# A change to a kernel

A Trainium2 kernel in raw Bass for eight cores. Each change is traced through the code before it is run; then its result is given, and at the end why.

## The inputs

From the reference program:

~~~python
D_MODEL = 1024
BATCH = 1
SEQ = 1024
DEPTH = 2
DEC_BATCH = 8
DEC_SEQ = 4
PAST_LEN = 2048
PAGE_SIZE = 128
D_MIX = D_MODEL
D_A = D_MIX // 2
HEAD_A = 64
N_HEADS_A = D_A // HEAD_A
LORA_W = 64
LORA_A = 64
LORA_G = 128
D_A_PROJ = 3 * D_A + LORA_W + LORA_A + LORA_G
SPLITS_A = (D_A, 2 * D_A, 3 * D_A, 3 * D_A + LORA_W, 3 * D_A + LORA_W + LORA_A)
D_B = D_MIX - D_A
S5_GROUP = 16
N_GROUPS_B = D_B // S5_GROUP
S5_STATE = 64
D_IN_AB = D_A_PROJ + D_B
HEAD_C = 128
HALF_C = HEAD_C // 2
N_HEADS_C = D_MIX // HEAD_C
SCALE_C = HALF_C ** -0.5
Q_BLOCK = 128
D_FF = 4 * D_MODEL
RMS_EPS = 1e-6
GN_EPS = 64e-5
DECAY_SCALE = math.exp(-0.5)
LAMBDA_INIT = 0.8 - 0.6 * math.exp(-0.3 * 1)
NEG_INF = -1e30
F32 = jnp.float32
kernel_name = 'hybrid_rwkv7_s5_diffattn_decoder_step'
~~~

The reference program's inputs, by name, type and shape, before any split over the cores:

~~~text
x_prompt: float32 [1, 1024, 1024]
x_sample: float32 [8, 4, 1024]
state_shift: float32 [8, 1792]
state_wkv: float32 [8, 8, 64, 64]
state_ssm_re: float32 [8, 32, 64]
state_ssm_im: float32 [8, 32, 64]
cache_k: float32 [160, 128, 8, 128]
cache_v: float32 [160, 128, 8, 128]
page_table: int32 [8, 16]
c_prompt: float32 [1, 1024]
c_sample: float32 [8, 1024]
norm_mix: float32 [2, 1024]
norm_mlp: float32 [2, 1024]
norm_f: float32 [1024]
w_ada: float32 [2, 1024, 6144]
b_ada: float32 [2, 6144]
w_out: float32 [2, 1024, 1024]
w_up: float32 [2, 1024, 4096]
w_down: float32 [2, 4096, 1024]
w_in_ab: float32 [1024, 2304]
rwkv_mu: float32 [1792]
rwkv_w0: float32 [512]
rwkv_w_up: float32 [64, 512]
rwkv_a0: float32 [512]
rwkv_a_up: float32 [64, 512]
rwkv_g_up: float32 [128, 512]
rwkv_k_k: float32 [512]
rwkv_k_a: float32 [512]
rwkv_r_k: float32 [8, 64]
rwkv_lnx_w: float32 [512]
rwkv_lnx_b: float32 [512]
s5_lam_re: float32 [32, 64]
s5_lam_im: float32 [32, 64]
s5_log_dt: float32 [32]
s5_b_re: float32 [32, 64, 16]
s5_b_im: float32 [32, 64, 16]
s5_c_re: float32 [32, 16, 64]
s5_c_im: float32 [32, 16, 64]
s5_d: float32 [32, 16]
s5_w_glu: float32 [512, 512]
s5_b_glu: float32 [512]
diff_w_qkv: float32 [1024, 3072]
diff_lq1: float32 [64]
diff_lk1: float32 [64]
diff_lq2: float32 [64]
diff_lk2: float32 [64]
diff_subln: float32 [128]
~~~

## The kernel

This version passes the check below. Parts that the changes do not touch are left out, as marked.

~~~python
import math
from contextlib import ExitStack
import numpy as np
import concourse.bass as bass
from concourse import mybir
F32 = mybir.dt.float32
I32 = mybir.dt.int32
F32R = mybir.dt.float32r
ALU = mybir.AluOpType
ACT = mybir.ActivationFunctionType
AX = mybir.AxisListType
P = 128
# ... lines 13 to 27 left out
C64 = 64
# ... lines 29 to 35 left out
EPS, GN_EPS = 1e-6, 64e-5
# ... lines 37 to 94 left out
    before = [i for i in range(n) if slot_of(i) == slot_of(n)]
# ... lines 96 to 123 left out
KIND = {step: kind for kind, steps in {
# ... lines 125 to 131 left out
    "post": "mean_sum centered qo_sq var_sum var_read gn_std qn_used gate_sum mix_tile",
# ... lines 133 to 163 left out
    def when(self, *step):
        if self.known is None:
            return self.sem("first_build"), 1
        name, value = self.known[step]
        return self.sem(name), value
# ... lines 169 to 196 left out
N_ALL = N_PAIR * N_TILE
N_POST = 6
# ... lines 199 to 201 left out
def slots():
    for s in range(-TILE_LAG, TILE_LAG * (N_ALL - 1) + N_STAGE + N_POST):
# ... lines 204 to 208 left out
        post = (g, t) if 0 <= g < N_ALL and t < N_POST else None
        step = s - SAMPLE_FIRST if 0 <= s - SAMPLE_FIRST < SAMPLE_STEPS else None
        yield s, old, new, prep, post, step
# ... lines 212 to 215 left out
        steps = [("z", j + 1, *divmod(i, KT)) for i in range(3 * len(CHUNKS) * KT)]
# ... lines 217 to 227 left out
    bank, before, last, u = {}, {}, {6: None, 7: None}, 0
# ... lines 229 to 249 left out
class Memory:
    def __init__(self, nc, ctx):
# ... lines 252 to 288 left out
        self.core = sb("core_sb", [P, 1 + CORES])
# ... lines 290 to 293 left out
        self.eps = sb("eps", [P, 4])
        self.banks = ctx.enter_context(nc.psum_tensor("banks", [P, 8, 512], F32))
# ... lines 296 to 311 left out
        self.S, self.S1 = r.take(C64), r.take(C64)
# ... lines 313 to 329 left out
        self.RN, self.KN, self.SQo, self.RV = (r.take(P) for _ in range(4))
# ... lines 331 to 444 left out
    sig, when = led.sig, led.when
# ... lines 446 to 475 left out
def gpsimd_program(nc, block, led, m, a, o):
    sig, when = led.sig, led.when
    @block.gpsimd
    def _(pool):
# ... lines 480 to 515 left out
        do(nc.gpsimd.memset(m.eps[:, 0:1], EPS))
        do(nc.gpsimd.memset(m.eps[:, 1:2], GN_EPS))
        do(nc.gpsimd.memset(m.eps[:, 2:3], LN_SCALE / 2), ("masks",))
# ... lines 519 to 586 left out
def tensor_program(nc, block, led, m):
    sig, when = led.sig, led.when
    banks = m.banks
    @block.tensor
    def _(pe):
# ... lines 592 to 758 left out
        for s, old, new, prep, post, step in slots():
# ... lines 760 to 762 left out
            tensor_rwkv_around(pe, led, m, mm, s % TILE_LAG, prep, post)
# ... lines 764 to 930 left out
    sig, when = led.sig, led.when
    j, _, cols = place(g)
    banks, p = m.banks, g % 2
# ... lines 934 to 939 left out
    def cell(bank, ch, i, n=1):
# ... lines 941 to 985 left out
    elif stage == S_F:
        pe.wait_ge(*when("d8_added", g))
        pe.wait_ge(*when("d8_copied", g))
        pe.wait_ge(*when("tm_ready", g))
        for h, u in enumerate(us):
            for ch, cs in enumerate(HALF):
                mm(cell(b, ch, 2 + h), PW[cs, 0, u, :], FF[cs, u, :])
            for ch, cs in enumerate(HALF):
                last = mm(cell(c, ch, h), m.G4[cs, p, h, A_KK, :], TM[cs, p, 2, HALF[h]])
        last.then_inc(*sig("pe", ("f4p", g)))
    elif stage in (S_L1, S_M1):
        lv = int(stage == S_M1)
        pe.wait_ge(*when("f_level", g, lv))
        if stage == S_L1 and g:
            pe.wait_ge(*when("o_read", g - 1, 0))
        for h, u in enumerate(us):
            for ch, cs in enumerate(HALF):
                mm(cell(a, ch, h), FF[cs, u, :], m.eye[cs, :])
            for ch, cs in enumerate(HALF):
                last = mm(cell(b, ch, h), m.G3[cs, p, h, 1 + lv, :], FF[cs, u, :])
        last.then_inc(*sig("pe", ("level_p1", g, lv)))
    elif stage in (S_L2, S_M2):
        lv = int(stage == S_M2)
        pe.wait_ge(*when("level_copied", g, lv))
        pe.wait_ge(*when("level_copied_t", g, lv))
        for h, u in enumerate(us):
            for ch, cs in enumerate(HALF):
                last = mm(cell(b, ch, 2 + h), FT[cs, u, :], PW[cs, 0, u, :])
        last.then_inc(*sig("pe", ("level_p2", g, lv)))
    elif stage == S_XY:
        pe.wait_ge(*when("f_level", g, 2))
        pe.wait_ge(*when("rhs_ready", g))
        for h, u in enumerate(us):
            for ch, cs in enumerate(HALF):
                last = mm(cell(c, ch, 2 * h, 2), FF[cs, u, :], m.RHS[cs, p, h, :, :])
        last.then_inc(*sig("pe", ("xy", g)))
    elif stage == S_ZQ:
        pe.wait_ge(*when("xy_copied", g))
        X, Y = XY[:, p, 0, :, :], XY[:, p, 1, :, :]
        def each(i, lhs, rhs, start=True, stop=True):
            for h, ch in units:
                cs = HALF[ch]
                ins = mm(cell((b, c)[ch], h, i), lhs(cs, h), rhs(cs, h), start, stop)
            return ins
        def gram(i):
            return lambda cs, h: m.G4[cs, p, h, i, :]
        def turned(i):
            return lambda cs, h: TM[cs, p, i, HALF[h]]
        each(0, lambda cs, h: X[cs, h, :], gram(A_RB))
        each(1, turned(2), gram(A_RK), True, False)
        each(1, lambda cs, h: Y[cs, h, :], gram(A_RB), False, True)
        each(2, lambda cs, h: X[cs, h, :], turned(1))
        each(3, turned(0), turned(2), True, False)
        each(3, turned(1), lambda cs, h: Y[cs, h, :], False, True).then_inc(*sig("pe", ("zq", g)))
    else:
        ch = stage - S_C0
        bank, k = (a, b)[ch], g % N_TILE
        if ch == 0:
            pe.wait_ge(*when("zt_ready", g))
            pe.wait_ge(*when("q_copied", g))
            if g + 1 < N_ALL:
                pe.wait_ge(*when("tm_ready", g + 1))
        pe.wait_ge(*when("state", j, 2 * k + ch))
        for hs in HALF:
            mm(banks[hs, bank, C64:P], m.QTD[hs, 2 * p + ch, 1, :], m.S[hs, :])
        for hs in HALF:
            last = mm(banks[hs, bank, 0:C64], m.S[hs, :], m.ZTt[hs, p, 64 * ch:64 * ch + 64])
        last.then_inc(*sig("pe", ("state_new", g, ch)))
def tensor_rwkv_around(pe, led, m, mm, i, prep, post):
    sig, when = led.sig, led.when
    around, g, q = m.banks[:, 5, :], prep and prep[0], post and post[0]
    def sums(at, lhs, rhs, step):
        mm(around[:, at * P:at * P + P], lhs, rhs).then_inc(*sig("pe", step))
    if i == 1:
        if post:
            pe.wait_ge(*when("qo_sq", q))
            sums(1, m.bd1[:, :], m.SQo, ("var_sum", q))
        if prep:
            if g:
                pe.wait_ge(*when("bon", g - 1))
            pe.wait_ge(*when("prep_sq", g))
            sums(0, m.bd1[:, :], m.SQ, ("kk_sum", g))
    elif i == 3:
        if post:
            pe.wait_ge(*when("var_read", q))
        if prep:
            pe.wait_ge(*when("kk_clamped", g))
            sums(2, m.bd1[:, :], m.RK, ("bonus_sum", g))
        if post:
            j, _, cols = place(q)
            sums(3, m.lorw[:, 1, j * P:j * P + P], m.sgd[:, cols], ("gate_sum", q))
    elif i == TILE_LAG - 1 and post:
        pe.wait_ge(*when("rw_free", q))
        sums(0, m.bd1[:, :], m.QO[:, q % 2, :], ("mean_sum", q))
def tensor_few(pe, led, m, mm, tr, step):
    sig, when = led.sig, led.when
    bank = m.banks[:, 7, :]
    rows = m.banks[0:N16, 7, :]
    halves = (slice(0, C64), slice(C64, P))
    A_KK, A_RK, D_T, A_RB = range(4)
    units = [(j, h, hs) for j in range(N_PAIR) for h, hs in enumerate(halves)]
    if step == 1:
        pe.wait_ge(*when(*unit_free(LAST_ON[7])))
        pe.wait_ge(*when("few_lc"))
        pe.wait_ge(*when("s0_in"))
        mm(bank[:, 0:N16], m.bd1[:, :], m.few_sq)
        mm(bank[:, N16:2 * N16], m.bd1[:, :], m.few_rk)
        for j in range(N_PAIR):
            last = tr(bank[:, 64 + j * C64:64 + j * C64 + C64], m.SOUT[:, 1, j * P:j * P + P])
        last.then_inc(*sig("pe", ("few_sums",)))
    elif step == 5:
        pe.wait_ge(*when("few_ready"))
        for i, src in enumerate((m.few_kb[:, 0, :], m.few_kb[:, 1, :], None, m.few_kr[:, 0, :])):
            last = tr(rows[:, i * P:i * P + P], m.few_v if src is None else src)
        last.then_inc(*sig("pe", ("few_turned",)))
    elif step == 7:
        pe.wait_ge(*when("few_copied"))
        for h in range(2):
            for i in range(2):
                mm(rows[:, h * 80 + 32 * i:h * 80 + 32 * i + 32].rearrange("p (i t) -> p i t", i=2), m.few_kah[:, h, i, :], m.few_kr)
            last = mm(rows[:, h * 80 + 64:h * 80 + 80], m.few_kr[:, 0, :], m.few_kah[:, h, 1, :])
        last.then_inc(*sig("pe", ("few_grams",)))
    elif step == 9:
        pe.wait_ge(*when("few_masked"))
        for h in range(2):
            mm(rows[:, h * N16:h * N16 + N16], m.fewG[:, h, D_T, :], m.fewG3[:, h, :])
            last = mm(rows[:, 64 + h * C64:64 + h * C64 + C64], m.fewG[:, h, A_KK, :], m.fewM[:, 2, halves[h]])
        last.then_inc(*sig("pe", ("few_d2",)))
    elif step == 11:
        pe.wait_ge(*when("few_d2_copied"))
        for h in range(2):
            last = mm(rows[:, h * N16:h * N16 + N16], m.few_pw[:, h, :], m.few_ff[:, h, :])
        last.then_inc(*sig("pe", ("few_d4",)))
    elif step == 13:
        pe.wait_ge(*when("few_f"))
        for h in range(2):
            last = mm(rows[:, h * P:h * P + P], m.few_ff[:, h, :], m.fewRHS[:, h, :, :])
        last.then_inc(*sig("pe", ("few_xy",)))
    elif step == 15:
        pe.wait_ge(*when("few_xy_copied"))
        zz, qq = (bank[:, 32 * i:32 * i + 32].rearrange("p (h t) -> p h t", h=2) for i in range(2))
        mm(zz, m.fewXY[:, 0, :, :], m.fewG[:, :, A_RB, :])
        mm(qq, m.fewM[:, 2, :], m.fewG[:, :, A_RK, :], True, False)
        mm(qq, m.fewXY[:, 1, :, :], m.fewG[:, :, A_RB, :], False, True)
        for j, h, hs in units:
            last = mm(bank[hs, 64 + j * C64:64 + j * C64 + C64], m.fewXY[:, 0, h, :], m.fewKB[:, 1, j, hs])
        last.then_inc(*sig("pe", ("few_zq",)))
    elif step == 17:
        pe.wait_ge(*when("few_zq_copied"))
        for j, h, hs in units:
            out = bank[hs, j * C64:j * C64 + C64]
            mm(out, m.fewKB[:, 0, j, hs], m.fewM[:, 2, hs], True, False)
            mm(out, m.fewKB[:, 1, j, hs], m.fewXY[:, 1, h, :], False, True)
        for j, h, hs in units:
            last = mm(bank[hs, 256 + j * TS:256 + j * TS + TS], m.few_s[hs, j, :], m.few_zt[hs, j * TS:j * TS + TS])
        last.then_inc(*sig("pe", ("few_du",)))
    elif step == 19:
        pe.wait_ge(*when("few_du_copied"))
        for j, h, hs in units:
            mm(bank[hs, j * C64:j * C64 + C64], m.few_tt[hs, j, :], m.few_s[hs, j, :])
        mm(bank[:, 256:256 + N16], m.bd1[:, :], m.few_qo).then_inc(*sig("pe", ("few_state",)))
    elif step == 21:
        pe.wait_ge(*when("few_square"))
        mm(bank[:, 0:N16], m.bd1[:, :], m.few_sq)
        for j in range(N_PAIR):
            last = mm(bank[:, N16 + j * TS:N16 + j * TS + TS], m.lorw[:, 1, j * P:j * P + P], m.sgd[:, TP:T])
        last.then_inc(*sig("pe", ("few_var",)))
    elif step == 24:
# ... lines 1154 to 1158 left out
    sig, when = led.sig, led.when
    banks = m.banks
# ... lines 1161 to 1251 left out
    sig, when = led.sig, led.when
    banks = m.banks
# ... lines 1254 to 1320 left out
def vector_program(nc, block, led, m):
    sig, when = led.sig, led.when
    banks, v = m.banks, nc.vector
    vec = m.vec
    @block.vector
    def _(ve):
# ... lines 1327 to 1332 left out
        def ts(out, x, s1, o1, s2=None, o2=None, steps=()):
            do(v.tensor_scalar(out, x, s1, None, o1) if o2 is None else v.tensor_scalar(out, x, s1, s2, o1, o2), *steps)
        def stt(out, x, s, y, o1, o2, *steps):
# ... lines 1336 to 1345 left out
        V_ = dict(ve=ve, do=do, tt=tt, ts=ts, stt=stt, cp=cp, red=red)
# ... lines 1347 to 1429 left out
        def z_mixed(n, c, bank, *steps):
# ... lines 1431 to 1433 left out
            def add(t, cnt, src, *done):
                stt(Z[:, t:t + cnt], src, mu, Z[:, t:t + cnt], ALU.mult, ALU.add, *done)
# ... lines 1436 to 1456 left out
        for s, old, new, prep, post, step in slots():
            for tile in (old, new):
                if tile:
                    vector_rwkv_stage(led, m, V_, *tile)
            if prep:
                vector_rwkv_prep(led, m, V_, *prep)
            if post:
                vector_rwkv_post(led, m, V_, *post)
            if step is not None:
                vector_few(led, m, V_, step)
            fill(late)
            late = PLAN.get(s, ())
        vector_s5(nc, led, m, V_)
# ... lines 1470 to 1482 left out
        def residual_tile(k, gate):
# ... lines 1484 to 1487 left out
            stt(two, banks[:, s:s + 2, 0:CH], gate[:, 0:1], two, ALU.mult, ALU.add)
            stt(x[:, 2 * CH:TP], banks[:, s + 2, 0:TAIL], gate[:, 0:1], x[:, 2 * CH:TP], ALU.mult, ALU.add)
            return n, x[:, TP:T], banks[:, s + 2, TAIL:TAIL + NS], gate[:, 1:2]
        def residual(n, x, ps, gate, *steps):
            stt(x, ps, gate, x, ALU.mult, ALU.add, ("set_free", n), *steps)
# ... lines 1493 to 1539 left out
        def own_rows(dst, block, n, *steps):
            ts(dst, block(0), m.core[:, 1:2], ALU.mult)
            for c in range(1, n):
                stt(dst, block(c), m.core[:, 1 + c:2 + c], dst, ALU.mult, ALU.add, *(steps if c == n - 1 else []))
# ... lines 1544 to 1564 left out
        for s in range(H_C + 1):
# ... lines 1566 to 1572 left out
            if s >= 1:
# ... lines 1574 to 1578 left out
                stt(P0, P1, st[:, 8:9], P0, ALU.mult, ALU.add, ("probs", s - 1))
        vector_sample_attention(nc, led, m, V_)
# ... lines 1581 to 1586 left out
        stt(m.oo, m.oo, m.st[:, 0, 0:1], m.ro, ALU.mult, ALU.mult, ("o_normed",))
# ... lines 1588 to 1619 left out
def masked_grams(m, tt, stt, p, full, single, g):
# ... lines 1621 to 1624 left out
    stt(F, m.G4[:, p, :, 2, :], -1.0, mid(m.eye, 2), ALU.mult, ALU.add, ("f_first", g))
def vector_rwkv_stage(led, m, V_, g, stage):
    ve, do, tt, ts, stt, cp = (V_[x] for x in ("ve", "do", "tt", "ts", "stt", "cp"))
    when, banks, p = led.when, m.banks, g % 2
    j, k, _ = place(g)
    a, b, c = 4, 2 * p, 2 * p + 1
    KR1, QO = m.KR[:, g % 3, 1, :], m.QO[:, p, :]
    us = slice(2 * p, 2 * p + 2)
    F, PW = m.FF[:, us, :], m.PW
    def cells(bank, first=0):
        return banks[:, bank, first * C64:first * C64 + P].rearrange("p (u t) -> p u t", t=C64)
    if stage == S_TM:
        ve.wait_ge(*when("grams", g))
        masked_grams(m, tt, stt, p, banks[:, b:c + 1, 0:256].rearrange("p h (i t) -> p h i t", t=C64),
                     banks[:, b:c + 1, 256:256 + C64], g)
    elif stage == S_D2:
        ve.wait_ge(*when("d2", g))
        cp(PW[:, 0, us, :], cells(b), ("d2_copied", g))
    elif stage == S_D4:
        ve.wait_ge(*when("d4", g))
        tt(F, F, cells(b, 2), ALU.add)
        cp(PW[:, 0, us, :], cells(b), ("d4_copied", g))
    elif stage == S_D8:
        ve.wait_ge(*when("d8", g))
        tt(F, F, cells(b, 2), ALU.add, ("d8_added", g))
    elif stage == S_F:
        ve.wait_ge(*when("f4p", g))
        tt(F, F, cells(b, 2), ALU.add, ("f_level", g, 0))
    elif stage in (S_L1, S_M1):
        lv = int(stage == S_M1)
        ve.wait_ge(*when("level_p1", g, lv))
        cp(PW[:, 0, us, :], cells(b), ("level_copied", g, lv))
    elif stage in (S_L2, S_M2):
        lv = int(stage == S_M2)
        ve.wait_ge(*when("level_p2", g, lv))
        tt(F, F, cells(b, 2), ALU.subtract, ("f_level", g, lv + 1))
    elif stage == S_ZQ:
        ve.wait_ge(*when("zq", g))
        tt(m.ZTt[:, p, 0:C64], KR1[:, 0:C64], banks[:, b, 0:C64], ALU.add, ("zt_first", g))
        ve.wait_ge(*when("q_first", g))
        tt(m.ZTt[:, p, C64:P], KR1[:, C64:P], banks[:, c, 0:C64], ALU.add, ("zt_ready", g))
    elif stage in (S_C0, S_C1):
        ch = stage - S_C0
        q, bank = 2 * k + ch, (a, b)[ch]
        Q, _, D = (m.QTD[:, 2 * p + ch, i, :] for i in range(3))
        if ch == 0:
            ve.wait_ge(*when("q_copied", g))
        stt(m.S1, m.S, m.E1[:, g % 3, ch, C64:C64 + 1], D, ALU.mult, ALU.add)
        ve.wait_ge(*when("state_new", g, ch))
        if q == 2 * N_TILE - 1:
            tt(m.SF[:, j, :], m.S1, banks[:, bank, C64:P], ALU.add)
            do(m.nc_vector.memset(m.S, 0.0), ("state", j + 1, 0))
        else:
            tt(m.S, m.S1, banks[:, bank, C64:P], ALU.add, ("state", j, q + 1))
        tt(QO[:, ch * C64:ch * C64 + C64], banks[:, bank, 0:C64], Q, ALU.add, ("o_read", g, ch), *([("rw_free", g)] if ch else []))
def vector_rwkv_prep(led, m, V_, g, r):
    ve, do, tt, ts, stt, cp = (V_[x] for x in ("ve", "do", "tt", "ts", "stt", "cp"))
    when, around, p, M = led.when, m.banks[:, 5, :], g % 2, ALU.mult
    j, k, cols = place(g)
    Zr, Zk, Zv = (m.Z[:, j % 2, i, cols] for i in range(3))
    KA, KB, KR, E1 = m.KA[:, p, :, :], m.KB[:, p, :, :], m.KR[:, g % 3, :, :], m.E1[:, g % 3, :, :]
    def chunks(ap):
        return ap.rearrange("p (c t) -> p c t", c=2)
    if r == 0:
        if k == 0:
            ve.wait_ge(*when("lw_ready", j))
        do(m.nc_vector.tensor_tensor_scan(m.Lc, m.rowm, m.LWA[:, 0, j, cols], 0.0, M, ALU.add), ("prep_lc", g))
    elif r == 1:
        ve.wait_ge(*when("prep_am", g))
        tt(KA[:, 0, :], m.Am, Zk, M)
        stt(m.RK, Zr, m.vec("rwkv_r_k", j), KA[:, 0, :], M, M, ("rk_ready", g))
    elif r == 2:
        ve.wait_ge(*when("kk_sum", g))
        ts(m.RN, around[:, 0:P], KK_MIN, ALU.max, steps=[("kk_clamped", g)])
        ve.wait_ge(*when("e_l", g))
        tt(chunks(KR[:, 1, :]), chunks(Zr), E1[:, :, 1:C64 + 1], M)
    elif r == 4:
        ve.wait_ge(*when("kk_norm", g))
        stt(m.KN, Zk, m.vec("rwkv_k_k", j), m.RN, M, M)
        tt(KA[:, 1, :], m.KN, m.LWA[:, 1, j, cols], M)
        tt(chunks(KR[:, 0, :]), chunks(m.KN), E1[:, :, 0:C64], M)
        ve.wait_ge(*when("bonus_sum", g))
        tt(m.BON[:, g % 4, :], around[:, 2 * P:3 * P], Zv, M, ("bon", g))
    elif r == 5:
        tt(KA, KA, mid(m.E2, 2), M)
        tt(KB.rearrange("p i (c t) -> p i c t", c=2), KA.rearrange("p i (c t) -> p i c t", c=2),
           E1[:, :, C64:C64 + 1].unsqueeze(1).to_broadcast([P, 2, 2, C64]), M, ("prep_done", g))
def vector_rwkv_post(led, m, V_, g, t):
    ve, tt, stt = (V_[x] for x in ("ve", "tt", "stt"))
    when, around, QO = led.when, m.banks[:, 5, :], m.QO[:, g % 2, :]
    j, _, cols = place(g)
    if t == 1:
        ve.wait_ge(*when("mean_sum", g))
        stt(QO, around[:, 0:P], -1.0 / C64, QO, ALU.mult, ALU.add, ("centered", g))
    elif t == 5:
        ve.wait_ge(*when("gn_std", g))
        tt(QO, QO, m.RV, ALU.mult, ("qn_used", g))
        stt(QO, QO, m.vec("rwkv_lnx_w", j), m.BON[:, g % 4, :], ALU.mult, ALU.add)
        ve.wait_ge(*when("gate_sum", g))
        stt(m.mT[:, j, cols], QO, m.vec("rwkv_lnx_b", j), around[:, 3 * P:4 * P], ALU.add, ALU.mult, ("mix_tile", g),
            *([("rwkv_done",)] if g == N_ALL - 1 else []))
def vector_few(led, m, V_, step):
    ve, do, tt, ts, stt, cp = (V_[x] for x in ("ve", "do", "tt", "ts", "stt", "cp"))
    when, M, A = led.when, ALU.mult, ALU.add
    bank, rows = m.banks[:, 7, :], m.banks[0:N16, 7, :]
    halves = (slice(0, C64), slice(C64, P))
    def z(i):
        return m.fewZ[:, :, i, :]
    def four(ap):
        return ap.rearrange("p (j t) -> p j t", j=N_PAIR)
    def per_pair(name):
        r = VEC[name][0]
        return rep(m.vecT[:, r:r + N_PAIR], TS)
    LW, LA = m.LWA[:, 0, :, TP:T], m.LWA[:, 1, :, TP:T]
    E1 = m.few_e1
    if step == 0:
        cp(four(m.few_e2), LW)
        do(m.nc_vector.tensor_tensor_scan(m.few_lc, m.few_row, m.few_e2, 0.0, M, A))
        tt(four(m.few_kn), z(1), per_pair("rwkv_k_k"), M)
        tt(m.few_sq, m.few_kn, m.few_kn, M)
        ts(four(m.few_rn), LA, -1.0, A)
        tt(four(m.few_rn), four(m.few_rn), per_pair("rwkv_k_a"), M)
        stt(four(m.few_ka[:, 0, :]), four(m.few_rn), 1.0, z(1), A, M)
        tt(four(m.few_rk), z(0), four(m.few_ka[:, 0, :]), M)
        tt(four(m.few_rk), four(m.few_rk), per_pair("rwkv_r_k"), M)
        cp(four(m.few_v), z(2), ("few_lc",))
    elif step == 2:
        ve.wait_ge(*when("few_sums"))
        ts(m.few_rn, bank[:, 0:N16], KK_MIN, ALU.max, steps=[("few_clamped",)])
        tt(m.few_bon, bank[:, N16:2 * N16], m.few_v, M)
        cp(m.few_s, bank[:, 64:64 + N_PAIR * C64].rearrange("p (j v) -> p j v", j=N_PAIR))
    elif step == 4:
        ve.wait_ge(*when("few_norm"))
        tt(m.few_kn, m.few_kn, m.few_rn, M)
        tt(four(m.few_kr[:, 0, :]), four(m.few_kn), E1[:, :, 0:TS], M)
        tt(four(m.few_kr[:, 1, :]), z(0), E1[:, :, 1:TS + 1], M)
        tt(four(m.few_ka[:, 1, :]), four(m.few_kn), LA, M)
        tt(m.few_ka, m.few_ka, mid(m.few_e2, 2), M)
        wc = E1[:, :, TS:TS + 1].unsqueeze(1).to_broadcast([P, 2, N_PAIR, TS])
        tt(m.few_kb.rearrange("p i (j t) -> p i j t", j=N_PAIR), m.few_ka.rearrange("p i (j t) -> p i j t", j=N_PAIR), wc, M)
        for h in range(2):
            ts(m.few_kah[:, h, :, :], m.few_ka, m.half[:, h:h + 1], M, steps=[("few_ready",)] if h else ())
    elif step == 6:
        ve.wait_ge(*when("few_turned"))
        cp(m.fewM, rows.rearrange("p (i c) -> p i c", i=4), ("few_copied",))
        cp(m.fewRHS[:, :, 0, :], m.fewM[:, 3, :].rearrange("p (h v) -> p h v", h=2))
        rows_of = m.few_rows.unsqueeze(2).to_broadcast([N16, N_PAIR, P])
        for i in range(2):
            tt(m.fewKB[:, i, :, :], mid(m.fewM[:, i, :], N_PAIR), rows_of, M)
    elif step == 8:
        ve.wait_ge(*when("few_grams"))
        full = rows[:, 0:160].rearrange("p (h x) -> p h x", h=2)
        tt(m.fewG, full[:, :, 0:64].rearrange("p h (i t) -> p h i t", i=4),
           m.msk4[:, 0:4, :].unsqueeze(1).to_broadcast([N16, 2, 4, N16]), M)
        tt(m.fewG3, full[:, :, 64:80], mid(m.msk4[:, 4, :], 2), M)
        stt(m.few_ff, m.fewG[:, :, 2, :], -1.0, mid(m.ident[0:N16, 0:N16], 2), M, A, ("few_masked",))
    elif step == 10:
        ve.wait_ge(*when("few_d2"))
        cp(m.few_pw, rows[:, 0:2 * N16].rearrange("p (h t) -> p h t", h=2))
        cp(m.fewRHS[:, :, 1, :], rows[:, 64:64 + P].rearrange("p (h v) -> p h v", h=2), ("few_d2_copied",))
    elif step == 12:
        ve.wait_ge(*when("few_d4"))
        tt(m.few_ff, m.few_ff, rows[:, 0:2 * N16].rearrange("p (h t) -> p h t", h=2), A, ("few_f",))
    elif step == 14:
        ve.wait_ge(*when("few_xy"))
        ts(m.fewXY, rows[:, 0:256].rearrange("p (h i v) -> p i h v", h=2, i=2), -1.0, M, steps=[("few_xy_copied",)])
    elif step == 16:
        ve.wait_ge(*when("few_zq"))
        for h, hs in enumerate(halves):
            tt(m.few_zt[hs, :], m.few_kr[hs, 1, :], bank[hs, h * N16:h * N16 + N16], A)
            cp(m.few_qt[hs, :], bank[hs, 32 + h * N16:32 + h * N16 + N16])
        cp(m.few_tt, bank[:, 64:64 + N_PAIR * C64].rearrange("p (j v) -> p j v", j=N_PAIR), ("few_zq_copied",))
    elif step == 18:
        tt(m.few_s1, m.few_s, E1[:, :, TS:TS + 1].to_broadcast([P, N_PAIR, C64]), M)
        ve.wait_ge(*when("few_du"))
        tt(m.few_s1, m.few_s1, bank[:, 0:N_PAIR * C64].rearrange("p (j v) -> p j v", j=N_PAIR), A)
        tt(m.few_qo, bank[:, 256:256 + N16], m.few_qt, A, ("few_du_copied",))
    elif step == 20:
        ve.wait_ge(*when("few_state"))
        tt(m.few_s1, m.few_s1, bank[:, 0:N_PAIR * C64].rearrange("p (j v) -> p j v", j=N_PAIR), A)
        stt(m.few_qo, bank[:, 256:256 + N16], -1.0 / C64, m.few_qo, M, A)
# ... lines 1806 to 1816 left out
def vector_s5(nc, led, m, V_):
    when = led.when
    ve, do, tt, ts, stt, cp = (V_[x] for x in ("ve", "do", "tt", "ts", "stt", "cp"))
    banks, v = m.banks, nc.vector
    A, S, M = ALU.add, ALU.subtract, ALU.mult
# ... lines 1822 to 1837 left out
    stt(TH, W2, -TWO_PI_HI, TH, M, A)
    stt(TH, W2, -TWO_PI_LO, TH, M, A)
# ... lines 1840 to 1897 left out
    for R, I in ((m.EC, m.ES), (m.FC, m.FS)):
# ... lines 1899 to 1958 left out
    for q in range(4):
# ... lines 1960 to 1963 left out
        for gg in range(8):
            g = 8 * q + gg
            stt(m.Tm[:, gg, :], m.ident[:, :], DC[:, g:g + 1], banks[:, 4 + gg // 4, (gg % 4) * P:(gg % 4) * P + P], M, A,
# ... lines 1967 to 1996 left out
def vector_sample_attention(nc, led, m, V_):
    when = led.when
    ve, do, tt, ts, stt, cp, red = (V_[x] for x in ("ve", "do", "tt", "ts", "stt", "cp", "red"))
    banks, v, ident = m.banks, nc.vector, m.ident
# ... lines 2001 to 2065 left out
def scalar_program(nc, block, led, m, a):
    sig, when = led.sig, led.when
    banks, vec = m.banks, m.vec
    @block.scalar
    def _(ac):
# ... lines 2071 to 2074 left out
        def act(out, x, f, *steps, bias=0.0, scale=1.0, accum=None):
            kw = {"accum_out": accum} if accum is not None else {}
            do(nc.scalar.activation(out, x, f, bias=bias, scale=scale, **kw), *steps)
# ... lines 2078 to 2109 left out
        def bias_rows(n, bank):
            layer, s = n // 24, (n % 24) * 2
            for h in range(2):
                act(m.modT[:, layer, s + h, :], banks[:, bank, 256 + h * 16:256 + h * 16 + ND], ACT.Identity,
                    *([("mod_biased", n)] if h else []), bias=m.bT[:, layer * 48 + s + h:layer * 48 + s + h + 1])
# ... lines 2115 to 2124 left out
        def roots(dst, step, **kw):
            n, s = next_set()
            act(m.eps[:, 3:4], m.eps[:, 0:1], ACT.Ln)
            ac.wait_ge(*when("set_done", n))
            for c, (t0, t1) in enumerate(CHUNKS):
                act(dst[:, t0:t1], banks[:, s + c, 0:t1 - t0], ACT.Ln, *([("set_free", n)] if c == 2 else []), **kw)
            act(dst, dst, ACT.Exp, step, scale=-0.5)
        def squares(layer, w, between=None):
# ... lines 2133 to 2139 left out
            if (layer, w) != (0, 0):
                roots(m.rstd, ("std", (layer, w)), bias=m.eps[:, 0:1])
        squares(0, 0)
        modulation(0, ADA_FIRST)
        roots(m.rstd, ("std", (0, 0)), bias=m.eps[:, 0:1])
        ac.wait_ge(*when("gain", 0, 0))
        for k in range(KT):
            ac.wait_ge(*when("h_scaled", 0, 0, k))
            h, G, sh = m.hT[:, k, :], m.gain[:, 0, 0, k, :], m.modT[:, 0, SH_M + k, :]
            for i, cols in enumerate((slice(0, TP), slice(TP, T))):
                act(h[:, cols], h[:, cols], ACT.Identity,
                    *([("h_ready", 0, 0, k)] + ([("h_ready", 0, 0)] if k == KT - 1 else []) if i else []),
                    bias=sh[:, i:i + 1], scale=G[:, i:i + 1])
        def z_scaled(n, c, bank):
# ... lines 2154 to 2160 left out
            act(Z[:, t0:t1], banks[:, bank, 0:t1 - t0], ACT.Copy, ("z_scaled", n, c), scale=m.keep[:, zi:zi + 1])
# ... lines 2162 to 2189 left out
        def decay_row(j, i):
# ... lines 2191 to 2194 left out
            for c, (t0, t1) in enumerate(CHUNKS):
                act(m.LWA[:, i, j, t0:t1], banks[:, s + c, 0:t1 - t0], ACT.Sigmoid,
                    *([("set_free", n), *([("lw_ready", j)] if i else [])] if c == 2 else []),
                    bias=vec(("rwkv_w0", "rwkv_a0")[i], j))
# ... lines 2199 to 2212 left out
        for s, old, new, prep, post, step in slots():
# ... lines 2214 to 2218 left out
            if post:
                scalar_rwkv_post(ac, led, m, act, *post)
            if s % TILE_LAG == 3:
                scalar_rwkv_roots(ac, led, m, act, prep[0] if prep else None, post[0] if post else None)
# ... lines 2223 to 2230 left out
        for i, (bank, cnt) in enumerate(((0, 512), (1, 512), (2, 512), (3, 256))):
            cp(m.shout[:, i * 512:i * 512 + cnt], banks[0:ND, bank, 0:cnt], *([("shout_ready",)] if i == 3 else []))
        c = m.c
        def crow(k):
# ... lines 2235 to 2243 left out
            act(dst[64:128], src[64:128], ACT.Copy, ("crow_copied", k), scale=sign)
        for i in range(U_UNITS):
# ... lines 2246 to 2257 left out
            if i == 9:
                ac.wait_ge(*when("angles"))
                act(c["MAG8"], c["W1"], ACT.Exp, scale=float(L8))
# ... lines 2261 to 2332 left out
        for ft in range(4):
# ... lines 2334 to 2337 left out
            for c, (t0, t1) in enumerate(CHUNKS):
                act(m.sT[:, t0:t1], banks[:, s + c, 0:t1 - t0], ACT.Sigmoid, *([("glu_sig", ft), ("set_free", n)] if c == 2 else []),
                    bias=vec("s5_b_glu", ft))
# ... lines 2341 to 2343 left out
        def split_norm(layer, w):
            for k in range(KT):
                ac.wait_ge(*when("h_scaled", layer, w, k))
                u, G, sh = m.sq[:, k % 2, :], m.gain[:, layer, w, k, :], m.modT[:, layer, (SH_M, SH_F)[w] + k, :]
                for i, cols in enumerate((slice(0, TP), slice(TP, T))):
                    act(u[:, cols], u[:, cols], ACT.Identity, bias=sh[:, i:i + 1], scale=G[:, i:i + 1])
# ... lines 2350 to 2398 left out
        for i in range(4):
            ac.wait_ge(*when("own_done", i))
            act(m.qo[:, 2 * i:2 * i + 2, :], banks[:, i % 4, 0:2 * TO].rearrange("p (h t) -> p h t", h=2), ACT.Copy,
                ("own_free", i), *([("q_own",)] if i == 3 else []), scale=0.125)
# ... lines 2403 to 2406 left out
        for s in range(H_C + 2):
            for c in range(2):
# ... lines 2409 to 2414 left out
                if s < H_C:
# ... lines 2416 to 2418 left out
                    act(m.Pp[:, s % 3, c, :], row, ACT.Exp, ("scores_free", s, c), bias=st[:, 2 + c:3 + c],
                        accum=st[:, 4 + c:5 + c])
                if s >= 2 and c == 1:
                    ac.wait_ge(*when("o_done", h))
                    cp(m.oo[:, h, 0:OWN], banks[:, 6 + s % 2, 0:P], ("o_copied", h))
        scalar_sample_attention(nc, ac, led, m, act, cp)
        ac.wait_ge(*when("oT_done"))
        act(m.sqo, m.oo, ACT.Square, ("o_sq",))
        ac.wait_ge(*when("o_summed"))
        ro = m.ro.rearrange("p k t -> p (k t)").rearrange("p (c t) -> p c t", c=3)
        act(ro, banks[:, 4:7, 0:KT * TO // 3], ACT.Ln, scale=float(D // P), bias=m.eps[:, 0:1])
        act(ro, ro, ACT.Exp, ("o_std",), scale=-0.5)
        def own_std(step):
            ac.wait_ge(*when("own_x", step))
            act(m.sqo, m.xo, ACT.Square, ("own_squares", step))
            ac.wait_ge(*when("own_summed", step))
            act(m.ro[:, 0, :], banks[:, 4, 0:TO], ACT.Ln, bias=m.eps[:, 0:1])
            act(m.ro[:, 0, :], m.ro[:, 0, :], ACT.Exp, ("own_std", step), scale=-0.5)
        own_std("mlp")
        i = 8
        for q in range(4):
            for k in range(4):
                ac.wait_ge(*when("own_done", i))
                act(m.mo[:, 2 * k:2 * k + 2, :], banks[:, i % 4, 0:2 * TO].rearrange("p (h t) -> p h t", h=2), ACT.Relu,
                    ("own_free", i), ("own_relu", i))
                i += 1
            i += 4
        own_std("final")
        ac.wait_ge(*when("y_turned_rows"))
        cp(m.yout[:, 0, :], banks[:, 0:2, :].rearrange("p b c -> p (b c)"))
        cp(m.yout[0:NS, 1, :], banks[0:NS, 2:4, :].rearrange("p b c -> p (b c)"), ("y_rows",))
def scalar_rwkv_stage(ac, led, m, act, cp, g, stage):
    when, banks, p = led.when, m.banks, g % 2
    a, b, c = 4, 2 * p, 2 * p + 1
    us = slice(2 * p, 2 * p + 2)
    def cells(bank):
        return banks[:, bank, 0:P].rearrange("p (u t) -> p u t", t=C64)
    if stage == S_D2:
        ac.wait_ge(*when("d2", g))
        cp(m.PW[:, 1, us, :], cells(c), ("d2_copied_t", g))
        ac.wait_ge(*when("tm_turned", g))
        cp(m.TM[:, p, :, :], banks[:, a, :].rearrange("p (i f) -> p i f", i=4), ("tm_ready", g))
    elif stage == S_D4:
        ac.wait_ge(*when("d4", g))
        cp(m.PW[:, 1, us, :], cells(c), ("d4_copied_t", g))
    elif stage == S_D8:
        ac.wait_ge(*when("d8", g))
        cp(m.PW[:, 0, us, :], cells(c), ("d8_copied", g))
    elif stage == S_F:
        ac.wait_ge(*when("f4p", g))
        cp(m.RHS[:, p, :, 1, :], banks[:, c, 0:2 * C64].rearrange("p (h v) -> p h v", h=2))
        cp(m.RHS[:, p, :, 0, :], m.TM[:, p, 3, :].rearrange("p (h v) -> p h v", h=2), ("rhs_ready", g))
    elif stage in (S_L1, S_M1):
        lv = int(stage == S_M1)
        ac.wait_ge(*when("level_p1", g, lv))
        cp(m.FT[:, us, :], cells(a), ("level_copied_t", g, lv))
    elif stage == S_XY:
        ac.wait_ge(*when("xy", g))
        act(m.XY[:, p, :, :, :], banks[:, c, 0:256].rearrange("p (h i v) -> p i h v", h=2, i=2), ACT.Copy, ("xy_copied", g), scale=-1.0)
    elif stage == S_ZQ:
        ac.wait_ge(*when("zq", g))
        cp(m.QTD[:, 2 * p + 1, :, :], banks[:, c, C64:256].rearrange("p (i t) -> p i t", t=C64), ("q_first", g))
        ac.wait_ge(*when("zt_first", g))
        cp(m.QTD[:, 2 * p, :, :], banks[:, b, C64:256].rearrange("p (i t) -> p i t", t=C64), ("q_copied", g))
def scalar_rwkv_prep(ac, led, m, act, g, r):
    when = led.when
    j, k, cols = place(g)
    if r == 0:
        if g:
            ac.wait_ge(*when("prep_done", g - 1))
        c = (k * P + P - 1) // CH
        ac.wait_ge(*(when("z_copied", j, 3 + c) if j else when("z_ready", z_number(0, 1))))
        act(m.SQ, m.Z[:, j % 2, 1, cols], ACT.Square, ("prep_sq", g), scale=m.vec("rwkv_k_k", j))
        act(m.Am, m.LWA[:, 1, j, cols], ACT.Identity, ("prep_am", g), scale=m.vec("rwkv_k_a", j), bias=m.kac[:, j:j + 1])
    elif r == 1:
        ac.wait_ge(*when("prep_lc", g))
        if g >= 3:
            ac.wait_ge(*when("rw_free", g - 3))
        act(m.E1[:, g % 3, :, 1:C64 + 1], m.Lc.rearrange("p (c t) -> p c t", c=2), ACT.Exp, scale=-DECAY)
        act(m.E2, m.Lc, ACT.Exp, ("e_l", g), scale=DECAY)
def scalar_rwkv_post(ac, led, m, act, g, t):
    when = led.when
    if t == 1:
        ac.wait_ge(*when("centered", g))
        act(m.SQo, m.QO[:, g % 2, :], ACT.Square, ("qo_sq", g))
def scalar_rwkv_roots(ac, led, m, act, prep, post):
    when = led.when
    if prep is not None:
        ac.wait_ge(*when("kk_clamped", prep))
        act(m.RN, m.RN, ACT.Ln, scale=KK_SCALE)
    if post is not None:
        if post:
            ac.wait_ge(*when("qn_used", post - 1))
        ac.wait_ge(*when("var_sum", post))
        act(m.RV, m.banks[:, 5, P:2 * P], ACT.Ln, ("var_read", post), scale=1.0 / C64, bias=m.eps[:, 1:2])
    if prep is not None:
        act(m.RN, m.RN, ACT.Exp, ("kk_norm", prep), scale=-0.5, bias=m.eps[:, 2:3])
    if post is not None:
        act(m.RV, m.RV, ACT.Exp, ("gn_std", post), scale=-0.5)
def scalar_few(ac, led, m, act, step):
    when, bank = led.when, m.banks[:, 7, :]
    lc = m.few_lc.rearrange("p (j t) -> p j t", j=N_PAIR)
    if step == 1:
        ac.wait_ge(*when("few_lc"))
        act(m.few_e1[:, :, 1:TS + 1], lc, ACT.Exp, scale=-DECAY)
        act(m.few_e2, m.few_lc, ACT.Exp, ("few_exp",), scale=DECAY)
    elif step == 3:
        ac.wait_ge(*when("few_clamped"))
        act(m.few_rn, m.few_rn, ACT.Ln, scale=KK_SCALE)
        act(m.few_rn, m.few_rn, ACT.Exp, ("few_norm",), scale=-0.5, bias=m.eps[:, 2:3])
    elif step == 22:
        ac.wait_ge(*when("few_var"))
        act(m.few_rv, bank[:, 0:N16], ACT.Ln, scale=1.0 / C64, bias=m.eps[:, 1:2])
        act(m.few_rv, m.few_rv, ACT.Exp, ("few_std",), scale=-0.5)
def scalar_sample_attention(nc, ac, led, m, act, cp):
    when = led.when
    banks = m.banks
    for b in range(NB):
        for p in range(N_PAGES):
            e = b * N_PAGES + p
            ac.wait_ge(*when("page_turned", e, 0))
            if e >= 2:
                ac.wait_ge(*when("page_scored", e - 2))
            cp(m.KTp[:, p % 2, 0:4, :], banks[:, 4, :].rearrange("p (h k) -> p h k", h=4), ("page_copied", e, 0))
        ac.wait_ge(*when("s_max", b))
        ss = m.ss
        if b:
            ac.wait_ge(*when("pts_done", b - 1))
        act(m.Ps[:, 0:2048], banks[:, 0:4, :].rearrange("p b k -> p (b k)"), ACT.Exp, bias=ss[:, 3:4],
            accum=ss[:, 4:5])
        act(m.Ps[:, 2048:2048 + NS], m.Sn[:, 0:NS], ACT.Exp, ("s_exp", b), bias=ss[:, 3:4], accum=ss[:, 5:6])
_OUTS = [("y_prompt", (1, OWN, D)), ("y_sample", (NB, TS, D)), ("p_shift", (1, 1792)), ("p_wkv", (1, 8, 64, 64)),
         ("p_ssm_re", (1, 32, 64)), ("p_ssm_im", (1, 32, 64)), ("p_k", (1, OWN, H_C, P)), ("p_v", (1, OWN, H_C, P)),
         ("s_shift", (NB, 1792)), ("s_wkv", (NB, 8, 64, 64)), ("s_ssm_re", (NB, 32, 64)), ("s_ssm_im", (NB, 32, 64)),
         ("s_k", (NB, TS, H_C, P)), ("s_v", (NB, TS, H_C, P))]
_BY_ROWS = ("y_prompt", "p_k", "p_v")
_BY_SAMPLE = ("x_sample", "state_shift", "state_wkv", "state_ssm_re", "state_ssm_im", "page_table", "c_sample")
def kernel(**inputs):
    import concourse.bacc as bacc
    from concourse.bass_utils import run_bass_kernel_spmd as run
    shared = {f"in_{k}": np.ascontiguousarray(v) for k, v in inputs.items() if k not in _BY_SAMPLE}
    maps = []
    for c in range(CORES):
        number = np.array([c * OWN] + [float(i == c) for i in range(CORES)], dtype=np.float32)
        maps.append({**shared, **{f"in_{k}": np.ascontiguousarray(inputs[k][c:c + 1]) for k in _BY_SAMPLE}, "in_core": number})
    def build(known):
        nc = bacc.Bacc("TRN2", target_bir_lowering=False, num_devices=CORES)
        a = {k[3:]: nc.dram_tensor(k, v.shape, mybir.dt.from_np(v.dtype), kind="ExternalInput").ap()
             for k, v in maps[0].items()}
        o = {n: nc.dram_tensor(f"out_{n}", s, F32, kind="ExternalOutput").ap() for n, s in _OUTS}
        return nc, decoder_step(nc, a, o, known)
    _, known = build(None)
    nc, _ = build(known)
    r = run(nc, maps, core_ids=list(range(CORES))).results
    def joined(n):
        if n in _BY_ROWS:
            return np.concatenate([r[c][f"out_{n}"] for c in range(CORES)], axis=1)
        if n.startswith("p_"):
            return r[0][f"out_{n}"]
        return np.concatenate([r[c][f"out_{n}"] for c in range(CORES)], axis=0)
    return tuple(joined(n) for n, _ in _OUTS)
~~~

## The check

Each version is built for the chip and then run in the instruction-level simulator with its race detector on. The run must end, and the outputs must be finite and agree with the reference within bounds. A version can fail by a data race, a semaphore race, a deadlock, NaN or inf, wrong values, a read of memory that it has not written, or a refusal by the build. The simulator fills memory that was never written with NaN and refuses most reads of bytes that still belong to an earlier tile.

## Change 1, to the kernel above

~~~diff
--- before.py
+++ after.py
@@ -1066,8 +1066,8 @@
             pe.wait_ge(*when("prep_sq", g))
             sums(0, m.bd1[:, :], m.SQ, ("kk_sum", g))
     elif i == 3:
-        if post:
-            pe.wait_ge(*when("var_read", q))
+        if post and q:
+            pe.wait_ge(*when("mix_tile", q - 1))
         if prep:
             pe.wait_ge(*when("kk_clamped", g))
             sums(2, m.bd1[:, :], m.RK, ("bonus_sum", g))
~~~

### Trace

1. There is a single hunk, in `tensor_rwkv_around`, branch `i == 3`. `pe.wait_ge(*when("var_read", q))` under `if post:` becomes `pe.wait_ge(*when("mix_tile", q - 1))` under `if post and q:`. It touches only TensorE's wait before two writes to PSUM bank 5: `sums(2, ...)` in columns 256:384 and `sums(3, ...)` in columns 384:512. No shape, operand or buffer changes.

2. Accesses to bank 5 (`around`), from the code:
 - TensorE writes columns 0:128 (`kk_sum`, `mean_sum`), 128:256 (`var_sum`), 256:384 (`bonus_sum`) and 384:512 (`gate_sum`).
 - VectorE reads 0:128 for `centered` and `kk_clamped`, 256:384 for `bon`, and 384:512 for `mix_tile`.
 - ScalarE reads 128:256 in `act(m.RV, m.banks[:, 5, P:2 * P], ACT.Ln, ("var_read", post), ...)`.
 All of them cover 128 partitions, so every quadrant is shared.

3. Is the new name valid and met without a cycle? `mix_tile` is signalled by `vector_rwkv_post` at `t == 5`. For q = 0 the guard skips the wait. For q = 1 it asks for `mix_tile` of tile 0. VectorE issues that before `centered` of tile 1 if posts follow tile order; the slot arithmetic is left out. TensorE has already waited at `i == 1` for `qo_sq` of q, which follows `centered` of q. The new wait therefore needs only work already behind that chain. No deadlock appears here, and `mix_tile` has no dependence on the gate sum of q.

4. Do bytes of the gate sum get overwritten early? `gate_sum` of q replaces the values read at `mix_tile` of q-1. The new wait orders that directly. For q = 0 there is no earlier gate reader. The bytes of 384:512 are covered.

5. Do bytes of the bonus sum get overwritten early? `pe.wait_ge(*when("bon", g - 1))` at `i == 1` precedes `kk_sum` of g, and so precedes the bonus matmul. Covered.

6. Do the bytes of the variance itself change under ScalarE? The next write to 128:256 is `var_sum` of q+1, behind `qo_sq` of q+1, a ScalarE instruction issued after `var_read` of q. That closes the byte hazard, so values alone are not at risk from overwriting.

7. What did the removed wait also order? It held both matmuls until ScalarE's read of bank 5 had completed. The Trainium skill's PSUM page says TensorE writing and ScalarE reading one bank and quadrant together is a collision even at disjoint columns, with a hardware error and wrong data in the reader. So the question is whether another line orders `var_read` before the two writes.

8. Middle trip with both prep g and post q. At `i == 1` TensorE writes `var_sum` and then `kk_sum`. VectorE reads the latter and signals `kk_clamped`. ScalarE, in `scalar_rwkv_roots`, waits for `kk_clamped`, runs `act(m.RN, m.RN, ACT.Ln, ...)`, waits for `var_sum`, then reads bank 5. TensorE at `i == 3` now waits for `mix_tile` of q-1, long satisfied, then `kk_clamped`, and writes bank 5 twice. The same signal releases both engines. Nothing orders the ScalarE read against either matmul. One 128-column Ln on ScalarE takes a few hundred nanoseconds, and two matmuls plus their dispatch fall in a similar span, so overlap is plausible across the many tiles.

9. First trip q = 0: the guard removes the wait altogether, and the same pair is released by `kk_clamped` if a prep is active. Last trip without prep: only `var_sum` precedes both the Ln and `gate_sum`, with TensorE free to issue the latter. Again unordered.

10. Does any other wait close it? `mean_sum` waits on `rw_free`, which comes later. `kk_norm` and `gn_std` follow the read on ScalarE, but TensorE waits on neither before these writes.

11. Is a bank overlap already tolerated here? `gate_sum` follows `bonus_sum` with no wait, while VectorE's `bon` read waits only for `bonus_sum`. That read also comes after `kk_norm` and three VectorE operations, so in time it tends to fall after the gate matmul. By contrast, the `zt_first` and `q_first` waits in stage `S_ZQ` keep VectorE and ScalarE off one bank at a time. How the detector judges disjoint columns is not in the printed lines, and this leaves some room for a pass.

12. Weighing: byte dependences, names and progress all close. The remaining fault is ScalarE's variance read in bank 5, unordered with the bonus and gate matmuls in the same bank. It is schedule-dependent but offered on every tile. The forecast is a reported PSUM bank conflict.

Verdict before the run: it fails with a data race (chance of passing: 27 in 100).

### Result

The version failed with a data race.

~~~text
PsumBankConflict: PSUM bank conflict (core 0): Activation READ(banks) and the earlier PE WRITE(banks) both use PSUM bank 5, partitions 0-31, and nothing orders them: the earlier instruction is PE instruction #625 and engine Activation is only synchronized with PE instructions through #623.
Prior Instruction I-1437 :  PE Matmult out=[dt.float32@banks_set+2944:[[4096, 128], [1, 128]]] in=[dt.float32@work_set+8220:[[16432, 128], [1, 128]], dt.float32@work_set+512:[[16432, 128], [1, 128]]] start_tensor_calc=True stop_tensor_calc=True tile_size=(128, 128) tile_position=(0, 0)  update:S[pe_post]++1
Current Instruction I-22836 : ACT Activation wait:S[pe_post]>=2 out=[dt.float32@mix_buffer_set+7028:[[8224, 128], [1, 128]]] in=[dt.float32@banks_set+2688:[[4096, 128], [1, 128]], dt.float32@eps_set+1:[[4, 128], [1, 1]], 0.015625, 0] func=ActivationFunctionType.Ln  update:S[scalar_post]++1
~~~

## Why change 1 failed

Another version passed the same check. Against the failing version:

~~~diff
--- before.py
+++ after.py
@@ -1066,8 +1066,8 @@
             pe.wait_ge(*when("prep_sq", g))
             sums(0, m.bd1[:, :], m.SQ, ("kk_sum", g))
     elif i == 3:
-        if post and q:
-            pe.wait_ge(*when("mix_tile", q - 1))
+        if post:
+            pe.wait_ge(*when("var_read", q))
         if prep:
             pe.wait_ge(*when("kk_clamped", g))
             sums(2, m.bd1[:, :], m.RK, ("bonus_sum", g))
@@ -1710,12 +1710,15 @@
         tt(KB.rearrange("p i (c t) -> p i c t", c=2), KA.rearrange("p i (c t) -> p i c t", c=2),
            E1[:, :, C64:C64 + 1].unsqueeze(1).to_broadcast([P, 2, 2, C64]), M, ("prep_done", g))
 def vector_rwkv_post(led, m, V_, g, t):
-    ve, tt, stt = (V_[x] for x in ("ve", "tt", "stt"))
+    ve, tt, ts, stt = (V_[x] for x in ("ve", "tt", "ts", "stt"))
     when, around, QO = led.when, m.banks[:, 5, :], m.QO[:, g % 2, :]
     j, _, cols = place(g)
     if t == 1:
         ve.wait_ge(*when("mean_sum", g))
         stt(QO, around[:, 0:P], -1.0 / C64, QO, ALU.mult, ALU.add, ("centered", g))
+    elif t == 3:
+        ve.wait_ge(*when("var_sum", g))
+        ts(m.RV, around[:, P:2 * P], 1.0 / C64, ALU.mult, GN_EPS, ALU.add, steps=[("var_read", g)])
     elif t == 5:
         ve.wait_ge(*when("gn_std", g))
         tt(QO, QO, m.RV, ALU.mult, ("qn_used", g))
@@ -2500,6 +2503,8 @@
     when = led.when
     if t == 1:
         ac.wait_ge(*when("centered", g))
+        if g:
+            ac.wait_ge(*when("var_sum", g - 1))
         act(m.SQo, m.QO[:, g % 2, :], ACT.Square, ("qo_sq", g))
 def scalar_rwkv_roots(ac, led, m, act, prep, post):
     when = led.when
@@ -2507,10 +2512,8 @@
         ac.wait_ge(*when("kk_clamped", prep))
         act(m.RN, m.RN, ACT.Ln, scale=KK_SCALE)
     if post is not None:
-        if post:
-            ac.wait_ge(*when("qn_used", post - 1))
-        ac.wait_ge(*when("var_sum", post))
-        act(m.RV, m.banks[:, 5, P:2 * P], ACT.Ln, ("var_read", post), scale=1.0 / C64, bias=m.eps[:, 1:2])
+        ac.wait_ge(*when("var_read", post))
+        act(m.RV, m.RV, ACT.Ln)
     if prep is not None:
         act(m.RN, m.RN, ACT.Exp, ("kk_norm", prep), scale=-0.5, bias=m.eps[:, 2:3])
     if post is not None:
~~~

The message names the pair. The bank starts at element 5 × 512 = 2560, so ScalarE's input at 2688 is columns 128:256 of bank 5: the variance read in `act(m.RV, m.banks[:, 5, P:2 * P], ACT.Ln, ("var_read", post), ...)`. TensorE's output at 2944 is columns 384:512: `sums(3, ..., ("gate_sum", q))`. The read waits for `S[pe_post]>=2`, which by count is `mean_sum`, then `var_sum`, of the first tile (likely), where `if post and q:` leaves no wait in the old one's place; `kk_clamped`, which TensorE still waits for if a prep is active, comes before the read on ScalarE and does not order it. Later tiles wait for `mix_tile` of q-1, which says nothing about this read (not run past the first report). TensorE may thus write the gate sum while ScalarE reads.

The deciding rule, in the message and the Trainium skill's PSUM page alike, is bank × quadrant, not columns. In the passing kernel `pe.wait_ge(*when("var_read", q))` protected this pair.

Hunk 1 restores that wait. Hunk 2 moves the bank read to VectorE, where `ts(...)` signals `var_read`; hunk 4 makes ScalarE work on `m.RV` alone. Bonus and gate matmuls then follow the read's completion: a cure, not a silenced check. On a chip, an overlap in time raises `PSUM_COLLISION` and can give the reader wrong data, by that page; whether it occurs in this kernel was not run.

The trace in hindsight. The forecast was right. Steps 7 and 8 decided it: the removed wait was all that ordered the variance read with the next matmuls. Step 9 rightly saw the unguarded first trip, which the count in the message points to.

One false phrase, in step 9: "only `var_sum` precedes both the Ln and `gate_sum`". For q above 0, `qn_used` of q-1 does too: ScalarE waits for it, and VectorE issues it before the `mix_tile` that TensorE waits for. The finding stands.

Step 11's doubt about disjoint columns is settled: the checker goes by bank and partitions. Its remark that the `bon` read "tends to fall after" the gate matmul was a timing guess, and "waits only for `bonus_sum`" is too narrow: VectorE waits for `kk_norm` first, and as the kernel above passes this check with that pair, some wait the step does not name probably orders it. Steps 3 and 6 lean on the left-out slot order.

To carry over. When a wait before a PSUM write is swapped for another, list every reader of the whole bank and quadrant that the old wait held off, not just readers of the overwritten columns, and check the first trip where a guard skips the new wait.
